# A change to a kernel

A Trainium2 kernel in raw Bass. Each change is traced through the code before it is run; then its result is given, and at the end why.

## The inputs

From the reference program:

~~~python
D_MODEL = 1024
BATCH = 1
SEQ = 256
DEPTH = 1
MIX_WIDTH = D_MODEL
N_MLSTM_HEADS = 4
MLSTM_HEAD_DIM = 128
MLSTM_WIDTH = N_MLSTM_HEADS * MLSTM_HEAD_DIM
N_SB_HEADS = 8
SB_HEAD_DIM = 64
SB_WIDTH = N_SB_HEADS * SB_HEAD_DIM
CONV_WIDTH = 4
MLSTM_CHUNK = 128
SB_BLOCK = 128
PROJ_WIDTH = 4 * MLSTM_WIDTH + 2 * N_MLSTM_HEADS + 3 * SB_WIDTH
PROJ_SPLITS = (2 * MLSTM_WIDTH, 3 * MLSTM_WIDTH, 4 * MLSTM_WIDTH,
               4 * MLSTM_WIDTH + N_MLSTM_HEADS, 4 * MLSTM_WIDTH + 2 * N_MLSTM_HEADS)
MEM_TOKENS = 256
N_XATTN_HEADS = 4
XATTN_HEAD_DIM = D_MODEL // N_XATTN_HEADS
PEER_HEADS = 8
PEER_N_KEYS = 128
PEER_N_EXPERTS = PEER_N_KEYS * PEER_N_KEYS
PEER_TOPK = 16
PEER_QUERY_DIM = 256
PEER_HALF = PEER_QUERY_DIM // 2
PEER_CHUNK = 128
EPS = 1e-6
DEPTH_2 = 2
N_META = 16
D_CONV = 512
CONV_A_WIDTH = 3
DN_HEADS = 4
DN_HEAD_DIM = 128
DN_DIM = DN_HEADS * DN_HEAD_DIM
DN_CONV_WIDTH = 4
DN_CHUNK = 64
D_MIX = D_CONV + DN_DIM
SWA_HEADS = 16
SWA_KV_HEADS = 4
def setup_inputs(seed=0):
    out = dict(first_inputs(seed))
    for name, value in second_inputs(seed + 1).items():
        if name != "x":
            out[name + "_2"] = value
    return out
def setup_inputs(seed=0):
    import zlib
    import numpy as np
    out = dict(_drawn_inputs(seed))
    spreads = {}
    factors = {'conv_b': 2.932,
     'igate_b': 64.0,
     'mlstm_norm_g': 3.519,
     'sb_norm_g': 3.438,
     'xattn_norm_g': 8.0,
     'mem_norm_g': 8.0,
     'ffn_norm_g': 7.608,
     'dn_norm_w_2': 3.315,
     'swa_q_norm_w_2': 8.0,
     'swa_k_norm_w_2': 8.0,
     'swa_sinks_2': 8.0}
    for name, (base, spread) in spreads.items():
        noise = np.random.default_rng([zlib.crc32(name.encode()), seed]).standard_normal(out[name].shape)
        drawn = base * np.exp(spread * noise) if base else spread * noise
        out[name] = __import__('jax').numpy.asarray(drawn.astype(out[name].dtype))
    for name, factor in factors.items():
        out[name] = (out[name] * factor).astype(out[name].dtype)
    return out
~~~

## The kernel

This version passes the check below. Parts that the changes do not touch are left out, as marked.

~~~python
from contextlib import ExitStack
import numpy as np
import concourse.bass as bass
from concourse import mybir
F32 = mybir.dt.float32
F32R = mybir.dt.float32r
U32 = mybir.dt.uint32
ALU = mybir.AluOpType
ACT = mybir.ActivationFunctionType
AX = mybir.AxisListType
P = 128
T1 = 256
# ... lines 13 to 16 left out
NEG = -1.0e30
LOWEST = -3.0e38
NSLOT = 4
SLOTW = 2048
CHUNKS = [(0, 16), (16, 128), (144, 128)]
HEAD = 385
LEVELS = [1, 2, 4, 8, 16, 32, 64]
VEC = [("mix_g", 8), ("xat_g", 8), ("mem_g", 8), ("ffn_g", 8), ("fin_g", 8), ("conv_w", 32), ("conv_b", 8),
       ("ml_g", 4), ("sb_g", 4), ("an0", 8), ("an1", 8), ("fn0", 8), ("fn1", 8), ("conv_a", 12), ("dn_conv", 48),
# ... lines 26 to 32 stand in the diff
    for name, n in layout:
        out[name] = (at, n)
        at += n
    return out, at
VCOL, NVEC = columns(VEC)
CCOL, NCON = columns(CON)
STREAM = [("w_in", 14, 8, 256), ("wkv", 8, 8, 256), ("w_out", 4, 8, 256),
          ("wq", 4, 8, 256), ("wo", 4, 8, 256), ("pq", 8, 8, 256),
          ("w_in2", 14, 8, 256), ("w_out2", 4, 4, 512), ("up0", 22, 8, 256), ("dn0", 16, 11, 128),
          ("sk", 2, 8, 256), ("sv", 2, 8, 256), ("sq", 4, 8, 256), ("so", 4, 4, 512),
# ... lines 43 to 46 left out
ORDER = [x for name, n, _, _ in STREAM
# ... lines 48 to 50 left out
SHAPE = {name: (kc, f) for name, _, kc, f in STREAM}
# ... lines 52 to 54 left out
STAGES = ["mix1", "peer", "fin", "mix2", "ffn0", "swa", "ffn1"]
# ... lines 56 to 70 left out
    def up(self, *key):
        assert self.marks.get(key, (self.sem,))[0] is self.sem
        self.n += 1
        self.marks[key] = (self.sem, self.n)
        self.ends[self.name] = (self.sem, self.n)
        return self.sem, 1
    def at(self, *key):
        return self.marks[key] if self.final else self.marks.get(key, (self.sem, 0))
    def now(self):
        return self.sem, self.n
    def end(self, name):
        return self.ends.get(name, (self.sem, 0)) if self.final else (self.sem, 0)
    def wait_ge(self, sem, value):
        if value and self.passed.get(sem.name, 0) < value:
            self.passed[sem.name] = value
            self.e.wait_ge(sem, value)
# ... lines 87 to 204 left out
def build(nc, d):
    top = ExitStack()
    with top:
        def sbuf(ctx, name, shape, dt=F32):
            return ctx.enter_context(nc.sbuf_tensor(name, shape, dt))
        def sem(name):
            return top.enter_context(nc.semaphore(name))
        T = Lane({s: sem(f"tensor_{s}") for s in STAGES})
        V = Lane({s: sem(f"vector_{s}") for s in STAGES})
        A = Lane({s: sem(f"scalar_{s}") for s in STAGES})
        G = Lane({s: sem(f"gpsimd_{s}") for s in STAGES})
        S = Lane({})
# ... lines 217 to 231 left out
        zero = top.enter_context(ExitStack())
# ... lines 233 to 302 left out
        with ExitStack() as ph:
# ... lines 304 to 316 left out
            AT, QKD, Qm, XX, Yb = ([sbuf(ph, f"{name}{ci}", [ln] + dims + [ln if sq else P])
# ... lines 318 to 324 left out
        FF = []
# ... lines 326 to 356 left out
        def vcol(name, i, np_=P):
            at, _ = VCOL[name]
            return vec[0:np_, at + i:at + i + 1]
        ident = C("ident")
# ... lines 361 to 365 left out
        def mm(out, pairs, start=True, stop=True):
            for k, pr in enumerate(pairs):
                ins = T.e.matmul(pr[2] if len(pr) > 2 else out, pr[0], pr[1], start=(start and k == 0),
                                 stop=(stop and k == len(pairs) - 1), skip_group_check=True)
            return ins
        def tr(out, in_, n):
            return T.e.transpose(out, in_, ident[0:n, 0:n])
        def copyA(out, in_):
            return A.e.activation(out, in_, ACT.Copy, bias=0.0, scale=1.0)
# ... lines 375 to 380 left out
        def ts(out, a, s1, op0, s2=None, op1=None):
            if op1 is None:
                return V.e.tensor_scalar(out, a, s1, None, op0)
            return V.e.tensor_scalar(out, a, s1, s2, op0, op1)
# ... lines 385 to 389 left out
        def low(n):
# ... lines 391 to 408 left out
        def weights(n):
            kc, f = SHAPE[ORDER[n][0]]
            return [w.rearrange("p (c f) -> p c f", c=kc) for w in (high(n), low(n))]
        def split_scalar(n):
# ... lines 413 to 415 left out
            copyA(high(n), slab(n)).then_inc(*A.up("whi", n))
        def split_vector(n):
            w = slab(n)
            V.wait_ge(*A.at("whi", n))
            V.e.tensor_tensor(low(n), w, high(n).bitcast(F32), ALU.subtract).then_inc(*V.up("wlo", n))
        def split_half_scalar(i):
            hs = slice(1024 * i, 1024 * i + 1024)
            A.wait_ge(*loaded(0))
            copyA(high(0)[:, hs], slab(0)[:, hs]).then_inc(*A.up("whi", 0, i))
        def split_half_vector(i):
            hs = slice(1024 * i, 1024 * i + 1024)
            V.wait_ge(*A.at("whi", 0, i))
            V.e.tensor_tensor(low(0)[:, hs], slab(0)[:, hs], high(0)[:, hs].bitcast(F32), ALU.subtract).then_inc(*V.up("wlo", 0, i))
# ... lines 429 to 454 left out
                    S.wait_ge(s_uv[(2 * P - 1) % NU], 16 * ((2 * P - 1) // NU + 1))
                S.e.dma_start(slab(n), d[ORDER[n][0]][ORDER[n][1], :, :]).then_inc(s_slab[n % NSLOT], 16)
        PJ = ([("w_in", i, j) for i in MIXED for j in range(2)] + [("wkv", i, j) for i in range(8) for j in range(2)]
              + [(name, i, j) for name in ("w_out", "wq", "wo", "pq") for i in range(8 if name == "pq" else 4) for j in range(2)])
        PJ2 = ([("w_in2", i, j) for i in MIXED2 for j in range(2)] + [("w_out2", i, j) for i in range(4) for j in range(4)])
        PJ3 = ([("sk", i, j) for i in range(2) for j in range(2)] + [("sv", i, j) for i in range(2) for j in range(3)]
               + [("sq", i, j) for i in range(4) for j in range(2)] + [("so", i, j) for i in range(4) for j in range(4)])
        PBANK = {u: (k % 2, us[k - 2] if k > 1 else None) for us in (PJ, PJ2, PJ3) for k, u in enumerate(us)}
# ... lines 463 to 468 stand in the diff
            return A if by_token else V
        def pbank(name, i, j):
            return B[PBANK[name, i, j][0]]
        def proj(name, i, j, rhs, width, ready):
            was = PBANK[name, i, j][1]
            split_tensor(PLACE[name, i])
            if was:
                T.wait_ge(*evac_lane(*was).at("ev", *was))
# ... lines 477 to 487 left out
        def proj_tok(name, i, j, lhs, block, last, ready):
# ... lines 489 to 491 left out
            w, o, was = weights(n), pbank(name, i, j)[0:ln, 0:f], PBANK[name, i, j][1]
# ... lines 493 to 507 left out
        def gain_vector(key, src, g, width, split, c):
            hi, lo = split
            V.wait_ge(*A.at(key, "hi", c))
            stt(lo[:, c, 0:width], src[:, c, 0:width], vcol(g, c), hi[:, c, 0:width].bitcast(F32),
                ALU.mult, ALU.subtract).then_inc(*V.up(key, "lo", c))
# ... lines 513 to 516 left out
        def columns_vector(key, blocks, bank, at):
            V.wait_ge(*T.at(key, "col"))
            for n, (_, ln) in enumerate(blocks):
                V.e.tensor_copy(rcol[0:ln, at + n:at + n + 1], bank[0:ln, 300 + n:301 + n]).then_inc(*V.up(key, "col"))
        def squares_gpsimd(key, width, sq=sqT):
            G.wait_ge(*A.at(key, "sq", 0))
            for c in range(1, NC):
                G.wait_ge(*A.at(key, "sq", c))
                if c > 1:
                    G.wait_ge(*G.now())
                G.e.tensor_tensor(sq[:, 0, 0:width], sq[:, 0, 0:width], sq[:, c, 0:width], ALU.add).then_inc(*G.up(key, "acc"))
        def sum_tensor(key, width, bank, sq=sqT):
            T.wait_ge(*G.at(key, "acc"))
# ... lines 530 to 623 left out
        def mlstm_tensor(h, s):
            ea, ex, b0, b1 = lstm_bufs(h)
            if s == 0:
# ... lines 627 to 634 left out
                mm(b0[:, :], [(bsel(h), mrow.rearrange("p a t -> p (a t)"))]).then_inc(*T.up("mb", h))
            elif s == 1:
# ... lines 637 to 643 left out
                mm(b1[:, T1:384], [(qk[:, 4 + h, P:T1], qk[:, h, P:T1])]).then_inc(*T.up("lS", h))
            elif s == 7:
# ... lines 646 to 651 left out
                mm(None, [(C("ones"), ea[:, 0:T1], b0[:, T1:512]), (C("ones"), ea[:, T1:384], b0[:, T1 + P:512])]).then_inc(*T.up("lN", h))
            elif s == 14:
                T.wait_ge(*A.at("lsq", h))
                mm(b1[:, 0:T1], [(C("o128"), ea[:, 0:T1])]).then_inc(*T.up("lR", h))
        def mlstm_vector(h, s):
            ea, ex, b0, b1 = lstm_bufs(h)
            e0 = ex[:, 0:T1]
            if s == 2:
# ... lines 660 to 662 left out
                stt(ea[:, 0:T1], b0[:, 0:T1], ccol[:, 0, h:h + 1], NMI[:, 0:T1], ALU.add, ALU.add).then_inc(*V.up("t0", h))
            elif s == 3:
                stt(ea[:, T1:384], b0[:, P:T1], ccol[:, 1, h:h + 1], NMI[:, T1:384], ALU.add, ALU.add).then_inc(*V.up("t1", h))
            elif s == 6:
                V.wait_ge(*A.at("te", h))
                V.wait_ge(*T.at("lS", h))
                stt(ea[:, :], b1[:, 0:384], float(128 ** -0.5), ea[:, :], ALU.mult, ALU.mult).then_inc(*V.up("tp", h))
            elif s == 8:
                V.wait_ge(*T.at("lN", h))
                V.wait_ge(*A.at("tx", h))
                V.e.tensor_tensor(e0, b0[:, T1:512], e0, ALU.max).then_inc(*V.up("m0", h))
            elif s == 9:
                V.wait_ge(*V.at("m0", h))
                stt(e0, b0[:, T1:512], -1.0, e0, ALU.mult, ALU.max).then_inc(*V.up("m1", h))
# ... lines 677 to 683 left out
            elif s == 12:
                V.wait_ge(*V.at("m3", h))
                V.e.tensor_tensor(e0, b0[:, 0:T1], e0, ALU.mult).then_inc(*V.up("num", h))
# ... lines 687 to 691 left out
        def mlstm_scalar(h, s):
            ea, ex, b0, b1 = lstm_bufs(h)
# ... lines 694 to 696 left out
            elif s == 5:
                act(ex[:, 0:T1], b0[:, T1:2 * T1], ACT.Exp).then_inc(*A.up("tx", h))
# ... lines 699 to 701 left out
            elif s == 15:
                A.wait_ge(*T.at("lR", h))
                act(ea[:, 0:T1], b1[:, 0:T1], ACT.Sqrt, bias=eps).then_inc(*A.up("lroot", h))
# ... lines 705 to 734 left out
        def stick_vector(h, s):
# ... lines 736 to 753 left out
            elif s == 7:
                V.wait_ge(*T.at("sC", h))
                V.e.tensor_tensor(a[:, :], z[:, :], b[:, 0:384], ALU.subtract).then_inc(*V.up("sz", h))
# ... lines 757 to 761 left out
        def stick_scalar(h, s):
# ... lines 763 to 772 left out
            elif s == 10:
                A.wait_ge(*T.at("sO", h))
                copyA(qs[lo:hi, p, :], b[lo:hi, 0:T1]).then_inc(*A.up("so", h))
# ... lines 776 to 829 left out
        def mix1_vector():
# ... lines 831 to 857 left out
            ts(li, li, vcol("ib", 0, 4), ALU.add).then_inc(*V.up("gate_rows", 0))
            ts(tmp, tmp, vcol("fb", 0, 4), ALU.add).then_inc(*V.up("gate_rows", 1))
# ... lines 860 to 873 left out
            ts(lf, tmp, -1.0, ALU.mult, s2=0.0, op1=ALU.max).then_inc(*V.up("fneg"))
# ... lines 875 to 878 left out
            V.e.tensor_tensor_scan(Bc, one1, lf, 0.0, ALU.mult, ALU.subtract).then_inc(*V.up("Bc"))
            V.wait_ge(*V.now())
            V.e.tensor_tensor(cc, li, Bc, ALU.subtract).then_inc(*V.up("cc"))
# ... lines 882 to 884 left out
            ts(rows[:, 6, :], tmp, -1.0, ALU.mult).then_inc(*V.up("mrow0"))
            V.wait_ge(*V.now())
            V.e.tensor_tensor(rows[:, 7, :], rows[:, 6, :], Bc, ALU.subtract).then_inc(*V.up("mrow"))
# ... lines 888 to 891 left out
            for x in MIX:
# ... lines 893 to 910 left out
                _, name, i, j = x
# ... lines 912 to 920 left out
        def mix1_scalar():
# ... lines 922 to 961 left out
            for x in MIX:
# ... lines 963 to 981 left out
                _, name, i, j = x
# ... lines 983 to 1060 left out
        def xat_tensor_item(x):
# ... lines 1062 to 1071 left out
            elif what == "xx":
                _, n, half = x
# ... lines 1074 to 1080 left out
            elif what == "wo":
                _, n, i, h = x
# ... lines 1083 to 1090 left out
            elif what == "ht":
                _, n, half = x
# ... lines 1093 to 1101 left out
            elif what == "q0":
                _, n, half = x
# ... lines 1104 to 1127 left out
        def xat_vector_item(x):
# ... lines 1129 to 1137 left out
            elif what == "ev":
                _, name, i, j = x
# ... lines 1140 to 1148 left out
            elif what == "xg":
                _, n, half = x
# ... lines 1151 to 1169 left out
            elif what == "hl":
                _, n, half = x
# ... lines 1172 to 1187 left out
        def xat_scalar_item(x):
# ... lines 1189 to 1208 left out
            elif what == "sq2":
                _, n, half = x
# ... lines 1211 to 1218 left out
            elif what == "hh":
                _, n, half = x
# ... lines 1221 to 1338 left out
                    V.e.tensor_tensor(o3, C("iota").unsqueeze(1).to_broadcast([P, 16, 16]),
                                      pf[:, side, :].unsqueeze(2).to_broadcast([P, 16, 16]), ALU.is_equal).then_inc(*V.up(*key, "hit", side))
# ... lines 1341 to 1356 left out
        def peer_vector():
# ... lines 1358 to 1361 left out
            ts(gfa[:, 8:9], eps, EPS, ALU.mult).then_inc(*V.up("eps2"))
# ... lines 1363 to 1412 left out
        def early_vector(k):
            at = VCOL["an0"][0]
            if k == 0:
                for c in range(NC):
                    ts(gf2(c), C("o1024"), vcol("fin_g", c), ALU.mult, s2=vcol("fin_g", c), op1=ALU.mult).then_inc(*V.up("gf2", 0, c))
# ... lines 1418 to 1422 left out
            elif 1 < k < 6:
                for c in (2 * k - 4, 2 * k - 3):
                    V.wait_ge(*A.at("early", "hi", c))
                    stt(HH[1][:, c, 16:144], XR[:, c, 0:P], gfa[:, c:c + 1], HH[0][:, c, 16:144].bitcast(F32),
                        ALU.mult, ALU.subtract).then_inc(*V.up("early", "lo", c))
                    V.wait_ge(*A.at("early", "meta", c))
                    stt(HH[1][:, c, 0:16], xT[:, c, 0:16], vec[:, at + c:at + c + 1], HH[0][:, c, 0:16].bitcast(F32),
                        ALU.mult, ALU.subtract).then_inc(*V.up("early", "metalo", c))
# ... lines 1431 to 1464 left out
        def peer_scalar_item(x):
# ... lines 1466 to 1473 left out
            elif x[0] == "gexp":
                _, n, h = x
# ... lines 1476 to 1482 left out
            elif x[0] == "v":
# ... lines 1484 to 1495 left out
                act(dg[q % NDG][:, :], ident, ACT.Copy, scale=acts[:, n, e_:e_ + 1]).then_inc(*A.up("diag", q))
# ... lines 1497 to 1505 left out
        def row_buffer_free(q):
            units = [(h, n) for h in range(4) for n in range(2)]
            if q == 0:
                for h in range(4):
                    G.wait_ge(*T.at("xO", h, 0))
            elif q in (1, 2):
                for u in units:
                    G.wait_ge(*T.at("xS", *u))
            elif q == 4:
                for u in units:
                    G.wait_ge(*T.at("xO", *u))
            else:
                for i in range(4):
                    for h in range(4):
                        G.wait_ge(*T.at("wo", 0 if q == 3 else 1, i, h))
        def peer_gpsimd_item(x):
            if x[0] == "u":
                q = x[1]
                n, e_ = slot(q)
                G.wait_ge(*V.at("idx", n, e_ // 16))
                if q >= NU:
                    G.wait_ge(*T.at("y", q - NU, 1))
# ... lines 1528 to 1597 left out
        def fin_vector():
            V.stage("fin")
            for c in range(NC):
                V.wait_ge(*A.at("an0", "hi", c))
                stt(HH[1][:, c, 144:T2], XR[:, c, P:T1], gfa[:, c:c + 1], HH[0][:, c, 144:T2].bitcast(F32),
                    ALU.mult, ALU.subtract).then_inc(*V.up("an0", "lo", c))
# ... lines 1604 to 1624 left out
        NL = [[i for i, q in enumerate(LEVELS) if q < ln] for _, ln in CHUNKS]
        CSTEPS = [9 + 4 * (len(x) - 1) for x in NL]
# ... lines 1627 to 1629 left out
        LV = C("lvl").rearrange("p (l i) -> p l i", l=7)
        CBANK = [(B[6], B[7]), (B[2], B[3]), (B[4], B[5])]
        RBANK = [(None, B[3], B[4], B[5]), (B[6], B[7], B[2], B[3]), (B[4], B[5], None, B[6])]
        qe = qkv[:, 0:4, :]
        def heads(bank, ln, n=None):
            n = n or ln
            return bank[0:ln, 0:4 * n].rearrange("p (h i) -> p h i", h=4)
        def wide(x):
            return x.unsqueeze(1).to_broadcast([x.shape[0], 4, x.shape[1]])
# ... lines 1639 to 1699 left out
        def part2_scalar(c):
            A.wait_ge(*T.at("pj", "w_in2", 13, 1))
            A.wait_ge(*V.at("mix2", c))
            copyA(HH[0][:, c, :], sqT[:, c, :]).then_inc(*A.up("m2hi", c))
        def part2_vector(c):
            V.wait_ge(*A.at("m2hi", c))
            V.e.tensor_tensor(HH[1][:, c, :], sqT[:, c, :], HH[0][:, c, :].bitcast(F32), ALU.subtract).then_inc(*V.up("m2lo", c))
# ... lines 1707 to 1773 left out
        def delta_scalar(what, h, s):
# ... lines 1775 to 1781 left out
            elif what == "bd" and s == 1:
                b = B[2 + h][:, 0:T2]
                A.wait_ge(*T.at("bd", h))
                A.wait_ge(*T.at("usum", 0))
                copyA(bbt[:, h, :], b).then_inc(*A.up("tb", h))
                act(ebT[:, h, :], b, ACT.Exp).then_inc(*A.up("tx2", h))
            elif what == "out" and s == 0:
                A.wait_ge(*A.at("o", 2))
                act(kbe[:, :, :], kbt[:, :, :], ACT.Square).then_inc(*A.up("osq"))
# ... lines 1791 to 1796 stand in the diff
            Q4, X4, Y4 = Qm[ci], XX[ci], Yb[ci]
            X, XT = X4[:, 0, :, :], X4[:, 1, :, :]
            def at(b, h):
                return b[0:ln, h * ln:h * ln + ln]
            if s == 1:
                T.wait_ge(*V.at("tv", 3))
                T.wait_ge(*A.at("tx2", 3))
                for h in range(4):
                    ins = mm(at(b0, h), [(qkv[:, 4 + h, w], kbt[:, h, w])])
                ins.then_inc(*T.up("kk", ci))
            elif s == 2:
# ... lines 1808 to 1813 stand in the diff
                    ins = tr(at(b0, h), XT[:, h, :], ln)
                ins.then_inc(*T.up("trX", ci))
            elif 7 <= s < CSTEPS[ci] - 2:
                l, k = 1 + (s - 7) // 4, (s - 7) % 4
                if k == 0:
                    T.wait_ge(*(A.at("X", ci) if l == 1 else V.at("XT", ci, l - 1)))
                    T.wait_ge(*G.at("Q", ci, l))
                    for h in range(4):
                        ins = mm(at(b1, h), [(Q4[:, l % 2, h, :], X[:, h, :])])
                    ins.then_inc(*T.up("QX", ci, l))
                elif k == 2:
                    T.wait_ge(*A.at("Y", ci, l))
                    for h in range(4):
                        ins = mm(at(b0, h), [(Y4[:, h, :], XT[:, h, :])])
                    ins.then_inc(*T.up("YX", ci, l))
                    if l + 1 in NL[ci]:
                        for h in range(4):
                            ins = mm(at(b1, h), [(XT[:, h, :], Y4[:, h, :])])
                        ins.then_inc(*T.up("XY", ci, l))
            elif s == CSTEPS[ci] - 2:
                T.wait_ge(*V.at("XT", ci, NL[ci][-1]))
                for h in range(4):
                    ins = tr(b0[0:ln, h * P:h * P + P], qkv[:, 8 + h, w], P)
                ins.then_inc(*T.up("trv", ci))
                if ci < 2:
                    for h in range(4):
                        ins = tr(b1[0:ln, h * P:h * P + P], qkv[:, 4 + h, w], P)
                    ins.then_inc(*T.up("trk", ci))
        def chunk_vector(ci, s):
            (s0, ln), (b0, b1) = CHUNKS[ci], CBANK[ci]
            w = slice(s0, s0 + ln)
            A4, D4, Q4, X4 = AT[ci], QKD[ci], Qm[ci], XX[ci]
            X, XT = X4[:, 0, :, :], X4[:, 1, :, :]
            if s == 0:
                for h in range(4):
                    V.wait_ge(*A.at("tb", h))
                    stt(A4[:, h, :], bbt[0:ln, h, w], cols[0:ln, ci, 0, h:h + 1], NMI[0:ln, 0:ln], ALU.subtract, ALU.add).then_inc(*V.up("dm", ci, h))
            elif s == 1 and ci < 2:
                V.e.tensor_tensor(el[0:ln, ci, 0, :], bbt[0:ln, :, s0 + ln - 1], cols[0:ln, ci, 0, :], ALU.subtract).then_inc(*V.up("el", ci))
            elif s == 3:
                V.wait_ge(*A.at("te2", ci))
# ... lines 1855 to 1861 stand in the diff
                V.wait_ge(*V.now())
                V.e.tensor_tensor(XT, wide(ident[0:ln, 0:ln]), Q4[:, 0, :, :], ALU.subtract).then_inc(*V.up("XT", ci, 0))
            elif 7 <= s < CSTEPS[ci] - 2:
                l, k = 1 + (s - 7) // 4, (s - 7) % 4
                if k == 3:
                    V.wait_ge(*T.at("YX", ci, l))
                    if l + 1 in NL[ci]:
                        V.wait_ge(*T.at("XY", ci, l))
                        V.e.tensor_tensor(X, X, heads(b1, ln), ALU.subtract).then_inc(*V.up("X", ci, l))
                    V.e.tensor_tensor(XT, XT, heads(b0, ln), ALU.subtract).then_inc(*V.up("XT", ci, l))
# ... lines 1872 to 1878 stand in the diff
            (s0, ln), (b0, b1) = CHUNKS[ci], CBANK[ci]
            if s == 1:
                A.wait_ge(*V.at("dm", ci, 3))
                act(AT[ci][:, :, :], AT[ci][:, :, :], ACT.Exp).then_inc(*A.up("te2", ci))
# ... lines 1883 to 1888 stand in the diff
            elif 7 <= s < CSTEPS[ci] - 2:
                l, k = 1 + (s - 7) // 4, (s - 7) % 4
                if k == 1:
                    A.wait_ge(*T.at("QX", ci, l))
                    copyA(Yb[ci][:, :, :], heads(b1, ln)).then_inc(*A.up("Y", ci, l))
            elif s == CSTEPS[ci] - 1:
                A.wait_ge(*T.at("trv", ci))
                if ci == 0:
                    A.wait_ge(*V.at("el", 0))
                copyA(Vb[ci], heads(b0, ln, P)).then_inc(*A.up("Vb", ci))
# ... lines 1899 to 1911 stand in the diff
            s0, ln = CHUNKS[ci]
            w = slice(s0, s0 + ln)
            bw, br, bs, bo = RBANK[ci]
            if s == 0:
                T.wait_ge(*V.at("St", ci - 1))
                T.wait_ge(*G.at("kbe"))
                for h in range(4):
                    ins = mm(bw[0:ln, h * P:h * P + P], [(kbe[:, h, w], St[:, h, :])])
                ins.then_inc(*T.up("wS", ci))
            elif s == 1:
# ... lines 1922 to 1928 left out
                T.wait_ge(*V.at("XT", ci, NL[ci][-1]))
                for h in range(4):
                    ins = mm(br[0:ln, h * P:h * P + P], [(XX[ci][:, 1, h, :], Vb[ci][:, h, :])])
                ins.then_inc(*T.up("XR", ci))
            elif s == 3:
# ... lines 1934 to 1939 left out
                T.wait_ge(*G.at("qe"))
# ... lines 1941 to 1946 left out
        def rec_vector(ci, s):
            s0, ln = CHUNKS[ci]
            bw, br, bs, bo = RBANK[ci]
            if s == 1 and ci:
                V.wait_ge(*T.at("wS", ci))
                V.wait_ge(*A.at("Vb", ci))
                V.e.tensor_tensor(Vb[ci], Vb[ci], bw[0:ln, :].rearrange("p (h i) -> p h i", h=4), ALU.subtract).then_inc(*V.up("R", ci))
            elif s == 4 and ci == 0:
                V.wait_ge(*T.at("dS", 0))
                V.wait_ge(*V.at("XT", 2, NL[2][-1]))
# ... lines 1957 to 1961 left out
        def rec_scalar(ci, s):
            s0, ln = CHUNKS[ci]
            bw, br, bs, bo = RBANK[ci]
            if s == 2:
# ... lines 1966 to 1968 left out
                else:
                    A.wait_ge(*V.at("XT", 2, NL[2][-1]))
                copyA(Vn[0:ln, :, :], br[0:ln, :].rearrange("p (h i) -> p h i", h=4)).then_inc(*A.up("Vn", ci))
            elif s == 4:
                A.wait_ge(*T.at("o", ci))
                A.wait_ge(*G.at("kbe"))
                copyA(kbt[:, :, s0:s0 + ln], bo[:, 0:4 * ln].rearrange("p (h i) -> p h i", h=4)).then_inc(*A.up("o", ci))
# ... lines 1976 to 2004 left out
        def side2_vector(i, j):
# ... lines 2006 to 2017 left out
            else:
# ... lines 2019 to 2025 left out
                elif part == 1:
# ... lines 2027 to 2029 left out
                    ts(cva[:, k, :], ain[:, k, 2:2 + T2], vcol("conv_a", 3 * c + 2), ALU.mult).then_inc(*V.up("ca0", c))
# ... lines 2031 to 2055 left out
        def mix2_vector():
# ... lines 2057 to 2074 left out
            ts(tmp2, tmp2, vcol("dtb", 0, 4), ALU.add).then_inc(*V.up("dtb"))
# ... lines 2076 to 2130 left out
        def decay_vector():
# ... lines 2132 to 2135 left out
            ts(gg, sp_, ea4, ALU.mult, s2=-1.0, op1=ALU.mult).then_inc(*V.up("gg"))
# ... lines 2137 to 2200 left out
        def mix2_gpsimd():
            G.stage("mix2")
            for x in MIX2:
                if x[0] == "kbe":
                    G.wait_ge(*V.at("tk", 3))
                    G.wait_ge(*A.at("tx2", 3))
                    G.wait_ge(*T.at("usum", 1))
                    G.e.tensor_tensor(kbe[:, :, :], kbt[:, :, :], ebT[:, :, :], ALU.mult).then_inc(*G.up("kbe"))
                elif x[0] == "chunk":
                    chunk_gpsimd(x[1], x[2])
                elif x[0] == "qe":
                    for ci in range(3):
                        G.wait_ge(*V.at("tqk", ci))
                    G.e.tensor_tensor(qe, qe, ebT[:, :, :], ALU.mult).then_inc(*G.up("qe"))
# ... lines 2215 to 2218 left out
        def ffn_tensor(l):
# ... lines 2220 to 2222 left out
            hn, actT, _, _ = FF[l]
# ... lines 2224 to 2254 left out
        def ffn_vector(l):
# ... lines 2256 to 2260 left out
            if l == 0:
                V.wait_ge(*G.at("qe"))
# ... lines 2263 to 2269 left out
            def low(c):
                V.wait_ge(*A.at("ahi", l, c))
                V.e.tensor_tensor(actT[1][:, c, 0:nt], ga[:, c % 3, 0:nt], actT[0][:, c, 0:nt].bitcast(F32), ALU.subtract).then_inc(*V.up("alo", l, c))
# ... lines 2273 to 2308 left out
        def ffn_scalar(l):
# ... lines 2310 to 2316 left out
            def high(c):
                A.wait_ge(*V.at("gmul", l, c))
                copyA(actT[0][:, c, 0:nt], ga[:, c % 3, 0:nt]).then_inc(*A.up("ahi", l, c))
# ... lines 2320 to 2379 left out
        def swa_tensor():
            T.stage("swa")
            for x in SWA:
# ... lines 2383 to 2386 left out
                elif x[0] == "pj":
                    _, name, i, j = x
# ... lines 2389 to 2457 left out
        def pair_tensor(k, s):
# ... lines 2459 to 2484 left out
            elif s == 9:
                T.wait_ge(*A.at("pt", k))
                T.wait_ge(*V.at("ptm", k))
                T.wait_ge(*A.at("ev", "sv", 1, 2))
# ... lines 2489 to 2497 left out
        def pair_vector(k, s):
# ... lines 2499 to 2510 left out
            elif s == 3:
                V.wait_ge(*V.at("mask", k))
                V.e.tensor_tensor(q[2], snk, q[1], ALU.subtract).then_inc(*V.up("sgap", k))
                ts(q[1], q[1], -1.0, ALU.mult).then_inc(*V.up("sneg", k))
# ... lines 2515 to 2531 left out
        def pair_scalar(k, s):
# ... lines 2533 to 2541 left out
            elif s == 8:
# ... lines 2543 to 2545 left out
                copyA(ptb[p % 5][:, 0:2 * np_, :].rearrange("p a i -> p (a i)"), B[5][:, 0:2 * np_ * P]).then_inc(*A.up("pt", k))
            elif s == 10 and n == 2:
                A.wait_ge(*T.at("aO", k))
                copyA(oT2[:, c, s0:s0 + P], ob(k)[:, 0:P]).then_inc(*A.up("o2h", k))
# ... lines 2550 to 2555 left out
        def meta_tensor(it, s):
            h0, hs = meta_heads(it)
            t = ORDINAL[it]
            if s == 0:
                T.wait_ge(*V.at("ev", "sq", h0 // 4 + 1, 1))
                T.wait_ge(*A.at("ev", "sv", 1, 2))
# ... lines 2562 to 2579 left out
        def meta_vector(it, s):
# ... lines 2581 to 2589 left out
            elif s == 2:
# ... lines 2591 to 2594 left out
                V.e.reduce_max(q[0], pm, AX.X).then_inc(*V.up("amax", it))
                V.wait_ge(*V.now())
                V.e.tensor_tensor(q[1], q[0], snk, ALU.max).then_inc(*V.up("smax", it))
            elif s == 3:
                V.wait_ge(*V.at("smax", it))
                V.e.tensor_tensor(q[2], snk, q[1], ALU.subtract).then_inc(*V.up("sgap", it))
                V.e.tensor_tensor(pm, pm, along(q[1]), ALU.subtract).then_inc(*V.up("sneg", it))
            elif s == 5:
                V.wait_ge(*A.at("aexp", it))
                V.e.reduce_sum(q[3], pm, AX.X).then_inc(*V.up("psum0", it))
# ... lines 2605 to 2612 left out
        def meta_scalar(it, s):
# ... lines 2614 to 2618 left out
            elif s == 9:
                A.wait_ge(*T.at("aT", it))
                copyA(pt0[:, hs, :], B[5][0:16, 0:128].rearrange("p (h j) -> p h j", h=8)).then_inc(*A.up("pt", it))
            elif s == 11:
                A.wait_ge(*T.at("aO", it))
                v4 = ob(it)[:, 0:128].rearrange("p (c i t) -> p c i t", c=4, i=2)
                for i in range(2):
                    lo = 64 * i
                    copyA(oT2[lo:lo + 64, h0 // 2:h0 // 2 + 4, 0:16], v4[lo:lo + 64, :, i, :]).then_inc(*A.up("o2", it))
        def attended(c):
            return [o2_of(2 * c + 1), o2_of(2 * c + 2), o2_of("m0" if c < 4 else "m1")]
        def high_scalar(c):
# ... lines 2631 to 2633 left out
            copyA(HH[0][:, c, :], oT2[:, c, :]).then_inc(*A.up("sohi", c))
        def low_vector(c):
            V.wait_ge(*A.at("sohi", c))
            V.e.tensor_tensor(HH[1][:, c, :], oT2[:, c, :], HH[0][:, c, :].bitcast(F32), ALU.subtract).then_inc(*V.up("solo", c))
# ... lines 2638 to 2646 left out
        def swa_vector():
# ... lines 2648 to 2651 left out
            for x in SWA:
# ... lines 2653 to 2661 left out
                elif x[0] == "pj":
                    _, name, i, j = x
# ... lines 2664 to 2694 left out
        def swa_scalar():
            A.stage("swa")
            A.wait_ge(*T.at("pj", "dn0", 15))
            for x in SWA:
# ... lines 2699 to 2704 left out
                if x[0] == "pj" and x[1] == "sv":
                    _, _, i, n = x
                    ln = CHUNKS[n][1]
                    A.wait_ge(*T.at("pj", "sv", i, n))
                    A.wait_ge(*V.at("an1", "col"))
                    act(vt2[0:ln, n, i * 256:i * 256 + 256], pbank("sv", i, n)[0:ln, 0:256], ACT.Copy,
                        scale=rcol[0:ln, n:n + 1]).then_inc(*A.up("ev", "sv", i, n))
                elif x[0] == "pj" and x[1] == "sk":
                    c = 2 * x[2] + x[3]
                    A.wait_ge(*V.at("ev", "sk", x[2], x[3]))
# ... lines 2715 to 2772 left out
        def gpsimd_program(e, final):
            G.begin(e, final)
# ... lines 2775 to 2777 left out
            G.stage("ffn0")
            squares_gpsimd("an1", T2)
            G.stage("swa")
# ... lines 2781 to 2783 left out
        block = top.enter_context(nc.Block())
        @block.sync
        def _(e):
            sync_program(e, True)
        @block.vector
        def _(e):
            vector_program(e, True)
        @block.scalar
        def _(e):
            scalar_program(e, True)
        @block.gpsimd
        def _(e):
            gpsimd_program(e, True)
        @block.tensor
        def _(e):
            tensor_program(e, True)
def constants():
    c = np.zeros((P, NCON), np.float32)
    def put(name, a):
        at, n = CCOL[name]
        c[0:a.shape[0], at:at + n] = a
    i = np.arange(P)
    put("ident", np.eye(P))
    put("o1024", np.full((P, P), 1.0 / 1024))
    put("o128", np.full((P, P), 1.0 / 128))
    put("bd64", (i[:, None] // 64 == i[None, :] // 64) / 64.0)
    put("ltri", (i[:, None] >= i[None, :]) * 1.0)
    put("ones", np.ones((P, P)))
    z = np.zeros((P, P))
    inc = np.where(i[:, None] <= i[None, :], 0.0, NEG)
    stc = np.where(i[:, None] < i[None, :], 0.0, NEG)
    put("nmi", np.concatenate([inc, z, inc], 1))
    put("nms", np.concatenate([stc, z, stc], 1))
    put("iota", np.broadcast_to(np.arange(16.0), (P, 16)))
    sel = np.zeros((4, 4, P))
    for h in range(4):
        sel[h, h, :] = 1.0
# ... lines 2821 to 2827 stand in the diff
    put("mb1", np.concatenate([m16, prev, cur], 1))
    put("mb0", np.concatenate([m16, cur], 1))
    put("mbm", cur[0:16, 0:16])
    put("one272", np.ones((P, 272)))
    put("eps", np.full((P, 1), EPS))
    put("selc", np.broadcast_to(np.eye(4).reshape(1, 16), (P, 16)))
    sq = np.zeros((P, 8, 16))
    for q in range(8):
        sq[0:64, q, 2 * q] = sq[64:P, q, 2 * q + 1] = 1.0
    put("selq", sq.reshape(P, 128))
# ... lines 2838 to 2843 left out
def kernel(**inputs):
# ... lines 2845 to 2850 left out
    def put(name, x):
        at, n = VCOL[name]
        vec[0:x.shape[0], at:at + n] = x
    for name, src in (("mix_g", "mix_norm_g"), ("xat_g", "xattn_norm_g"), ("mem_g", "mem_norm_g"), ("ffn_g", "ffn_norm_g"),
                      ("conv_b", "conv_b"), ("ml_g", "mlstm_norm_g"), ("sb_g", "sb_norm_g"), ("dn_g", "dn_norm_w_2")):
        put(name, cols_of(a[src][0]))
    put("fin_g", cols_of(a["final_norm_g"]))
    put("conv_w", cols_of(a["conv_w"][0].T))
    for l in range(2):
        put(f"an{l}", cols_of(a["attn_norm_w_2"][l]))
        put(f"fn{l}", cols_of(a["ffn_norm_w_2"][l]))
        put(f"fc{l}", cols_of(a["ffn_conv_w_2"][l].T))
    put("conv_a", cols_of(a["conv_a_w_2"][0].T))
    put("dn_conv", cols_of(a["dn_conv_w_2"][0].T))
    put("sq_g", cols_of(np.concatenate([a["swa_q_norm_w_2"][0]] * 2)))
    put("sk_g", cols_of(np.concatenate([a["swa_k_norm_w_2"][0]] * 2)))
    put("sinks", np.broadcast_to(a["swa_sinks_2"][0], (P, 16)))
    put("ib", a["igate_b"][0][:, None])
    put("fb", a["fgate_b"][0][:, None])
    put("alog", a["dn_a_log_2"][0][:, None])
    put("dtb", a["dn_dt_bias_2"][0][:, None])
# ... lines 2872 to 2881 left out
    arr["uv"] = np.concatenate([a["peer_u"][0], a["peer_v"][0]], 1)
    def twice(x):
        return np.repeat(x.reshape(D, 4, 1, 64), 2, axis=2).reshape(D, 512)
# ... lines 2885 to 2909 left out
~~~

## The check

Each version is built for the chip and then run in the instruction-level simulator with its race detector on. The run must end, and the outputs must be finite and agree with the reference within bounds. A version can fail by a data race, a semaphore race, a deadlock, NaN or inf, wrong values, a read of memory that it has not written, or a refusal by the build. The simulator fills memory that was never written with NaN and refuses most reads of bytes that still belong to an earlier tile.

## Change 1, to the kernel above

~~~diff
--- before.py
+++ after.py
@@ -26,7 +26,7 @@
        ("dn_g", 1), ("sq_g", 1), ("sk_g", 1), ("sinks", 16), ("fc0", 66), ("fc1", 66),
        ("ib", 1), ("fb", 1), ("alog", 1), ("dtb", 1)]
 CON = [("ident", 128), ("o1024", 128), ("eps", 1), ("ones", 128), ("o128", 128), ("bd64", 128), ("ltri", 128),
-       ("nmi", 384), ("nms", 384), ("iota", 16), ("sel", 512), ("lvl", 7 * 128), ("mb1", 272), ("mb0", 144),
+       ("nmi", 384), ("nms", 384), ("iota", 16), ("sel", 512), ("lvl", 7 * 64), ("mb1", 272), ("mb0", 144),
        ("mbm", 16), ("one272", 272), ("selc", 16), ("selq", 128)]
 def columns(layout):
     at, out = 0, {}
@@ -463,6 +463,8 @@
         PBANK[PJ[2]], PBANK[PJ[3]] = (6, None), (7, None)
         PBANK[PJ[4]], PBANK[PJ[5]] = (4, None), (5, None)
         PBANK[PJ[6]], PBANK[PJ[7]] = (0, PJ[0]), (1, PJ[1])
+        PBANK["sk", 1, 0], PBANK["sk", 1, 1] = (6, None), (7, None)
+        PBANK["sv", 0, 0], PBANK["sv", 0, 1] = (0, ("sk", 0, 0)), (1, ("sk", 0, 1))
         PBANK["pq", 1, 0], PBANK["pq", 1, 1] = (0, None), (1, None)
         def evac_lane(name, i, j):
             by_token = name == "sv" or (name == "w_in" and i in (4, 5, 12, 13)) or (name == "wkv" and i > 3)
@@ -1791,6 +1793,90 @@
             elif what == "out" and s == 2:
                 A.wait_ge(*T.at("osum"))
                 act(nrm[:, 0, :], B[7][0:4, 0:T2], ACT.Sqrt, bias=eps[0:4, :], scale=1.0 / 128).then_inc(*A.up("oroot"))
+        HALF = (slice(0, 64), slice(64, P))
+        TOP = 6
+        def halves(t, k):
+            return t[:, 2 * k:2 * k + 2, :].rearrange("p a (b j) -> p (a b) j", b=2)
+        def halved(ci):
+            x = XX[ci][:, 0, :, :]
+            return halves(x, 0), halves(x, 1), halves(Yb[ci], 0), halves(Qm[ci][:, 0, :, :], 1)
+        def level_halves(ci, l):
+            return halves(Qm[ci][:, l % 2, :, :], 0)
+        def cut(b, r, h):
+            return b[HALF[r], 64 * h:64 * h + 64]
+        def halves_tensor(ci, s):
+            b0, b1 = CBANK[ci]
+            X, XT, Y, _ = halved(ci)
+            both = [(h, r) for h in range(4) for r in range(2)]
+            if s == 5:
+                T.wait_ge(*V.at("XT", ci, 0))
+                for h, r in both:
+                    ins = mm(cut(b0, r, h), [(XT[HALF[r], h, :], ident[HALF[r], HALF[r]])])
+                ins.then_inc(*T.up("trX", ci))
+                return
+            l, k = 1 + (s - 7) // 4, (s - 7) % 4
+            if k == 0:
+                T.wait_ge(*(A.at("X", ci) if l == 1 else V.at("XT", ci, l - 1)))
+                if l < TOP:
+                    T.wait_ge(*G.at("Q", ci, l))
+                    for h, r in both:
+                        ins = mm(cut(b1, r, h), [(level_halves(ci, l)[HALF[r], h, :], X[HALF[r], h, :])])
+                else:
+                    for h in range(4):
+                        ins = mm(cut(b1, 1, h), [(AT[ci][HALF[0], h, HALF[1]], X[HALF[0], h, :])])
+                ins.then_inc(*T.up("QX", ci, l))
+            elif k == 2:
+                T.wait_ge(*A.at("Y", ci, l))
+                if l < TOP:
+                    for h, r in both:
+                        ins = mm(cut(b0, r, h), [(Y[HALF[r], h, :], XT[HALF[r], h, :])])
+                    ins.then_inc(*T.up("YX", ci, l))
+                    for h, r in both:
+                        if r == 0 or l + 1 < TOP:
+                            ins = mm(cut(b1, r, h), [(XT[HALF[r], h, :], Y[HALF[r], h, :])])
+                    ins.then_inc(*T.up("XY", ci, l))
+                else:
+                    for h in range(4):
+                        ins = mm(cut(b0, 0, h), [(Y[HALF[1], h, :], XX[ci][HALF[1], 1, h, HALF[1]])])
+                    ins.then_inc(*T.up("YX", ci, l))
+        def halves_vector(ci, s):
+            b0, b1 = heads(CBANK[ci][0], P, 64), heads(CBANK[ci][1], P, 64)
+            X, XT, _, AC = halved(ci)
+            F = XX[ci][:, 1, :, :]
+            if s == 4:
+                V.wait_ge(*V.at("ta", ci))
+                V.e.tensor_tensor(level_halves(ci, 0), AC, wide(LV[:, 0, :]), ALU.mult).then_inc(*V.up("Q0", ci))
+                V.wait_ge(*V.now())
+                V.e.tensor_tensor(XT, wide(LV[:, TOP, :]), level_halves(ci, 0), ALU.subtract).then_inc(*V.up("XT", ci, 0))
+                return
+            l, k = 1 + (s - 7) // 4, (s - 7) % 4
+            if k == 3:
+                V.wait_ge(*T.at("YX", ci, l))
+                if l == TOP:
+                    ts(F[HALF[0], :, HALF[1]], b0[HALF[0], :, :], -1.0, ALU.mult).then_inc(*V.up("XT", ci, l))
+                    return
+                V.wait_ge(*T.at("XY", ci, l))
+                if l + 1 < TOP:
+                    V.e.tensor_tensor(X, X, b1, ALU.subtract).then_inc(*V.up("X", ci, l))
+                    V.e.tensor_tensor(XT, XT, b0, ALU.subtract).then_inc(*V.up("XT", ci, l))
+                else:
+                    top = HALF[0]
+                    V.e.tensor_tensor(X[top, :, :], X[top, :, :], b1[top, :, :], ALU.subtract).then_inc(*V.up("X", ci, l))
+                    V.e.tensor_tensor(F[top, :, top], XT[top, :, :], b0[top, :, :], ALU.subtract).then_inc(*V.up("XT0", ci, l))
+                    low = HALF[1]
+                    V.e.tensor_tensor(F[low, :, low], XT[low, :, :], b0[low, :, :], ALU.subtract).then_inc(*V.up("XT", ci, l))
+        def halves_scalar(ci, s):
+            b0, b1 = heads(CBANK[ci][0], P, 64), heads(CBANK[ci][1], P, 64)
+            X, _, Y, _ = halved(ci)
+            if s == 6:
+                A.wait_ge(*T.at("trX", ci))
+                copyA(X, b0).then_inc(*A.up("X", ci))
+                return
+            l, k = 1 + (s - 7) // 4, (s - 7) % 4
+            if k == 1:
+                A.wait_ge(*T.at("QX", ci, l))
+                r = slice(0, P) if l < TOP else HALF[1]
+                copyA(Y[r, :, :], b1[r, :, :]).then_inc(*A.up("Y", ci, l))
         def chunk_tensor(ci, s):
             (s0, ln), (b0, b1) = CHUNKS[ci], CBANK[ci]
             w = slice(s0, s0 + ln)
@@ -1808,6 +1894,8 @@
                 for h in range(4):
                     ins = mm(at(b1, h), [(qkv[:, 4 + h, w], qkv[:, h, w])])
                 ins.then_inc(*T.up("qk2", ci))
+            elif ci and (s == 5 or 7 <= s < CSTEPS[ci] - 2):
+                halves_tensor(ci, s)
             elif s == 5:
                 T.wait_ge(*V.at("XT", ci, 0))
                 for h in range(4):
@@ -1855,7 +1943,15 @@
                 V.wait_ge(*T.at("qk2", ci))
                 V.e.tensor_tensor(D4[:, :, :], heads(b1, ln), A4[:, :, :], ALU.mult).then_inc(*V.up("tqk", ci))
                 V.wait_ge(*V.now())
-                V.e.tensor_tensor(A4[:, :, :], heads(b0, ln), A4[:, :, :], ALU.mult).then_inc(*V.up("ta", ci))
+                if ci:
+                    AC, full, top, low = halved(ci)[3], heads(b0, P), HALF[0], HALF[1]
+                    for r in HALF:
+                        V.e.tensor_tensor(AC[r, :, :], full[r, :, r], A4[r, :, r], ALU.mult).then_inc(*V.up("tac", ci))
+                    V.e.tensor_tensor(A4[top, :, low], full[top, :, low], A4[top, :, low], ALU.mult).then_inc(*V.up("ta", ci))
+                else:
+                    V.e.tensor_tensor(A4[:, :, :], heads(b0, ln), A4[:, :, :], ALU.mult).then_inc(*V.up("ta", ci))
+            elif ci and (s == 4 or 7 <= s < CSTEPS[ci] - 2):
+                halves_vector(ci, s)
             elif s == 4:
                 V.wait_ge(*V.at("ta", ci))
                 V.e.tensor_tensor(Q4[:, 0, :, :], A4[:, :, :], wide(LV[0:ln, 0, 0:ln]), ALU.mult).then_inc(*V.up("Q0", ci))
@@ -1872,7 +1968,8 @@
             elif s == CSTEPS[ci] - 1 and ci < 2:
                 V.wait_ge(*T.at("trk", ci))
                 V.wait_ge(*A.at("tel", ci))
-                V.wait_ge(*G.at("Q", ci, NL[ci][-1]))
+                if ci == 0:
+                    V.wait_ge(*G.at("Q", 0, NL[0][-1]))
                 V.e.tensor_tensor(Kd[ci], heads(b1, ln, P), el[0:ln, ci, 1, :].unsqueeze(2).to_broadcast([ln, 4, P]),
                                   ALU.mult).then_inc(*V.up("Kd", ci))
         def chunk_scalar(ci, s):
@@ -1883,6 +1980,8 @@
                 if ci < 2:
                     A.wait_ge(*V.at("el", ci))
                     act(el[0:ln, ci, 1, :], el[0:ln, ci, 0, :], ACT.Exp).then_inc(*A.up("tel", ci))
+            elif ci and (s == 6 or 7 <= s < CSTEPS[ci] - 2):
+                halves_scalar(ci, s)
             elif s == 6:
                 A.wait_ge(*T.at("trX", ci))
                 copyA(XX[ci][:, 0, :, :], heads(b0, ln)).then_inc(*A.up("X", ci))
@@ -1899,13 +1998,18 @@
         def chunk_gpsimd(ci, s):
             ln = CHUNKS[ci][1]
             def mask(l):
+                if ci:
+                    G.e.tensor_tensor(level_halves(ci, l), halved(ci)[3], wide(LV[:, l, :]), ALU.mult).then_inc(*G.up("Q", ci, l))
+                    return
                 G.e.tensor_tensor(Qm[ci][:, l % 2, :, :], AT[ci][:, :, :], wide(LV[0:ln, l, 0:ln]), ALU.mult).then_inc(*G.up("Q", ci, l))
             if s == 4:
                 G.wait_ge(*V.at("ta", ci))
+                if ci:
+                    G.e.memset(XX[ci][:, 1, :, HALF[0]], 0.0).then_inc(*G.up("zero", ci))
                 mask(1)
             elif 7 <= s < CSTEPS[ci] - 2 and (s - 7) % 4 == 1:
                 l = 1 + (s - 7) // 4
-                if l + 1 in NL[ci]:
+                if l + 1 in NL[ci] and l + 1 < TOP:
                     G.wait_ge(*(V.at("XT", ci, 0) if l == 1 else T.at("QX", ci, l - 1)))
                     mask(l + 1)
         def rec_tensor(ci, s):
@@ -2821,7 +2925,8 @@
     put("sel", sel.reshape(4, 512))
     lv = [((i[None, :] // (2 * q) == i[:, None] // (2 * q)) & (i[None, :] // q % 2 == 1) & (i[:, None] // q % 2 == 0)) * 1.0
           for q in LEVELS]
-    put("lvl", np.concatenate(lv, 1))
+    half = [np.concatenate([x[0:64, 0:64], x[64:P, 64:P]], 0) for x in lv[0:6] + [np.eye(P)]]
+    put("lvl", np.concatenate(half, 1))
     m16 = np.zeros((P, 16))
     cur = np.where(i[None, :] <= i[:, None], 0.0, NEG)
     prev = np.where(i[None, :] > i[:, None], 0.0, NEG)
~~~

### Trace

1. Hunks in order.
- `CON`: "lvl" shrinks from 7*128 to 7*64 columns, so `LV` is [128,7,64].
- `PBANK`: "sk" 1,0 and 1,1 move to banks 6 and 7 with no predecessor; "sv" 0,0 and 0,1 stay on banks 0 and 1 with new predecessors.
- New `halves`, `halved`, `level_halves`, `cut`, `halves_tensor/vector/scalar`: 64-wide views of `XX`, `Yb`, `Qm`, and matmuls into `CBANK` banks for ci = 1, 2.
- `chunk_tensor`, `chunk_vector`, `chunk_scalar`: route steps for ci > 0 to these; s == 3 writes `AC` and one block of `A4`; the wait on "Q" before "Kd" stays only for ci == 0.
- `chunk_gpsimd`: half-width `mask`, a memset of `XX[ci][:,1,:,0:64]` marked "zero", and no mask at level 6.
- `constants`: six folded level masks and a folded identity.

2. Constants and views. 7*64 = 448 columns; each `half` entry is [128,64], seven of them. `HEAD = 385` = 128+128+1+128 lies before "lvl" and is unchanged. For ci = 0, `LV[0:16, l, 0:16]` still reads the top block. Levels are `NL[0]` = 0..3, and `NL[1]` = `NL[2]` = 0..6, so `CSTEPS` = 21, 33, 33 and TOP = 6 is the last level.
The views are X = `XX[:,0,0:2,:]`, XT = `XX[:,0,2:4,:]`, F = `XX[:,1]`, Y = `Yb[:,0:2,:]`, AC = `Qm[:,0,2:4,:]`, level buffer = `Qm[:,l%2,0:2,:]`. Each is 256 floats per partition seen as [4,64]; none overlap.

3. First writes. At s == 3, `AC[r,:,:]` is written for both halves and `A4[top,:,low]`; the three instructions write disjoint bytes and "ta" is marked last. F columns 0:64 come from the memset, `F[top,:,top]` and `F[low,:,low]` at l = 5, `F[top,:,low]` at l = 6. All of F is written before `XX[ci][:, 1, h, :]` is read in "XR". Is the memset ordered, since nothing waits on "zero"? `mask(1)` follows it on the same counter; TensorE waits "Q" ci,1, VectorE waits "YX". Count n+1 is reached only after both increments, so the `F[top,:,top]` write comes later.

4. Arithmetic. With XT = blockdiag(T0,T1) and the level-6 block B = `AT[top,h,low]`: "QX" gives B^T X0 on partitions 64..127, Y is that, "YX" gives Y^T T1 = T0 B T1 on partitions 0..63, and `ts(..., -1.0)` stores its negative in the upper right. That is the earlier update at that level. At l = 5 only X[top] is updated, and only X[top] is read at l = 6. The values agree.

5. Semaphore chain. l = 1: "QX" waits "X" (ScalarE) and "Q"; "Y" waits "QX"; "YX" waits "Y"; VectorE waits "YX" and "XY". l = 3: `mask(4)` waits "QX" l=2, the last reader of buffer 0. l = 5: `l + 1 < TOP` fails, no mask, and l = 6 asks for none. `mask(2)` overwrites buffer 0 after "XT" ci,0. For ci = 0, l + 1 ≤ 3 < 6, unchanged. At l = 6 the `ts` reads only PSUM and writes a block no earlier VectorE instruction touches. Every waited key has a matching `up`.

6. The removed wait before "Kd". For ci = 1 it covered GpSimd reads of `AT`, which suggests `Kd` may share bytes with `AT`; its definition is left out. GpSimd now reads AC and last runs `mask(5)`, which precedes "QX" l=5 and so "trk". TensorE's read of `AT` at l = 6 precedes "trk" too, and the Trainium skill, "TensorE: Matmul & The Clock Gate", states that matmuls start and end in program order. That wait is no longer needed.

7. `PBANK`. PJ3 order: sk00 bank 0, sk01 bank 1, sk10, sk11, sv00, sv01, sv02. With sk10 and sk11 moved, the previous users of banks 0 and 1 are sk00 and sk01, as written. sv02 keeps (0, sv00). Who last touches banks 6 and 7 before the swa stage, and when `ob` reuses them, stands in lines left out; no finding is drawn.

8. The new matmuls into one bank. At s == 5, ci = 1, b0 = B[2]: (h0,r0) reads SBUF partitions 0..63 and writes PSUM partitions 0..63, columns 0..63; (h0,r1) reads partitions 64..127 and writes partitions 64..127, columns 0..63; (h1,r0) columns 64..127, and so on to (h3,r1) at columns 192..255. Operands start at 0 or 64, outputs at 0 or 64, which are legal tile positions. The r = 0 and r = 1 matmuls come from different row tiles and alternate into the same bank with no wait between. Do they collide? The Trainium skill, "PSUM — Partial Sum Buffer", quotes the vendor that different row tiles may not use one bank at once; the measured error is for one bank × quadrant. Here row tile 0 writes quadrants 0-1 and row tile 64 writes quadrants 2-3, so for l < 6 the pairs are disjoint by quadrant. By the vendor's wording by bank alone, the hazard stays open. Each matmul has start and stop set and accumulates nothing, so cleared written-bits do no harm.

9. Row tile changes within a quadrant. At l = 6, k = 0: row tile 0 writes b1 partitions 64..127, which row tile 64 last wrote at l = 4 "XY" and l = 5 "QX". The wait on "XT" ci,5 follows "XY" l=5, so those are complete. At k = 2: row tile 64 writes b0 partitions 0..63, last written by row tile 0 at l = 5, likewise ordered through "Y". Chunks use separate banks (6,7), (2,3), (4,5). "trv" into b0 waits "XT" ci,6.

10. Cross-engine bank use. k = 0 writes b1 after VectorE read it ("X" precedes "XT" on the counter). k = 2 writes b1 after "Y". At l = 1, b0 is rewritten after "X" via "QX" and "Y". At s == 5, b0 is rewritten after "XT" ci,0, which follows "ta". ScalarE reads b1 at k = 1 while VectorE is idle on it. At l = 6 `copyA` reads only the low half, freshly written. VectorE two-SBUF-input operations (`wide(LV)` with AC) start at partition 0; the low-half ones have one PSUM input. GpSimd touches SBUF only.

11. Weighing. Values, first writes and waits close on printed lines. The riskiest new access is the alternating r = 0 / r = 1 matmuls into one bank; `cut` keeps them on `b[HALF[r], ...]`, disjoint quadrants, though a check by whole bank would report a PSUM conflict at the first "trX". Second is the unseen reuse of banks 6 and 7. Neither is certain from the printed code, so the version is forecast to pass, with a data race as the likeliest alternative.

Verdict before the run: it passes the check (chance of passing: 62 in 100).

### Result

The version passed the check.

## Why change 1 passed

A near version failed with a data race:

~~~text
RaceCondition: Serialization hazard (Pool instruction with Q7 core 0 writing SBUF partitions 64-79 then Pool instruction with Q7 core 4 writing SBUF partitions 64-79): the earlier instruction is Pool instruction #283 and engine Pool is only synchronized with Pool instructions through #26 when the current instruction issues; two Q7 cores both reading, or both writing, the same 16 SBUF partitions at the same time can corrupt data and hang the Pool engine (seen on trn2 hardware). Make the Pool engine wait for the earlier instruction's completion before it issues the current one.
Earlier instruction:
[cut]
~~~

From that version to this one:

~~~diff
--- before.py
+++ after.py
@@ -2006,5 +2006,5 @@
                 G.wait_ge(*V.at("ta", ci))
                 if ci:
-                    G.e.memset(XX[ci][HALF[1], 1, :, HALF[0]], 0.0).then_inc(*G.up("zero", ci))
+                    G.e.memset(XX[ci][:, 1, :, HALF[0]], 0.0).then_inc(*G.up("zero", ci))
                 mask(1)
             elif 7 <= s < CSTEPS[ci] - 2 and (s - 7) % 4 == 1:
~~~

The version holds because the Pool instructions of `chunk_gpsimd` all start at partition 0. The weak place is s == 4, where the memset and `mask(1)` issue back to back with no wait between them.

The rule comes from the message: two Q7 cores both writing the same 16 SBUF partitions at once can corrupt data and hang the Pool engine. Cores are counted from the operand's start partition.

The near version zeroed `XX[ci][HALF[1], 1, :, HALF[0]]`, which starts at partition 64, so core 0 wrote partitions 64-79. `mask(1)` writes `level_halves(ci, 1)` from partition 0, so core 4 (64/16) writes partitions 64-79. The message is cut before it names the instructions, but the cores and their order match, the memset is the only line that differs, and `mask(1)` is the Pool instruction issued right after it. The bytes differ (`XX` against `Qm`), but the rule goes by partitions.

`G.e.memset(XX[ci][:, 1, :, HALF[0]], 0.0)` starts at partition 0, so each group of 16 partitions has the same core in both instructions.

The wider memset also zeroes `F[top, :, top]`, which VectorE writes at l = 5. That order holds: "Q" ci,1 counts after "zero" on the same semaphore, "QX" waits for it, and VectorE waits for "YX".

The trace in hindsight. One statement is false: step 2 calls every listed view 256 floats seen as [4,64], but F = `XX[:,1]` is 512 floats per partition, seen as [4,128]; the views still do not overlap. Steps 3 to 5 decided the forecast: first writes, arithmetic and waits all close. The trace missed the risk that the near version shows. Step 3 read the memset and `mask(1)` only for their semaphore count, and never compared their start partitions, so step 11 ranked other accesses as riskiest.

The result settles, for the simulator only, the doubt of steps 8 and 11 (two row tiles writing disjoint quadrants of one bank) and that of step 7 (banks 6 and 7). The row-tile case on a chip is not run. Step 6 guessed that `Kd` shares bytes with `AT`; steps 6 and 7 rested on left-out lines.

To carry over. When a GpSimd compute instruction is added next to another with no wait between them, compare their start partitions as well as their bytes. If the starts differ and both write the same 16 partitions, two Q7 cores meet there.
